# A change to a kernel

A Trainium2 kernel in Tile. Each change is traced through the code before it is run; then its result is given, and at the end why.

## The inputs

From the reference program:

~~~python
D_MODEL = 1024
BATCH = 1
SEQ = 2048
DEPTH = 1
N_HEADS_ATTN = 8
HEAD_DIM = 64
ATTN_WIDTH = N_HEADS_ATTN * HEAD_DIM
IDX_HEADS = 8
IDX_DIM = 32
TOPK_MAX = 256
Q_BLOCK = 128
CONV_WIDTH = D_MODEL - ATTN_WIDTH
CONV_GROUPS = 8
CONV_K = 3
MIX_WIDTH = ATTN_WIDTH + CONV_WIDTH
ROPE_THETA = 500000.0
ROPE_DIM = HEAD_DIM // 4
D_FF = ((-(-8 * D_MODEL // 3)) + 255) // 256 * 256
DEEPNORM_ALPHA = (2.0 * DEPTH) ** 0.25
DEEPNORM_BETA = (8.0 * DEPTH) ** -0.25
EPS = 1e-5
NEG_INF = -1e30
IN_SPLITS = (ATTN_WIDTH, HEAD_DIM, HEAD_DIM, IDX_HEADS * IDX_DIM, IDX_DIM, IDX_HEADS,
             CONV_WIDTH, CONV_WIDTH, CONV_WIDTH)
IN_COLS = sum(IN_SPLITS)
kernel_name = "hymba_dsa_shortconv_deepnorm_adaln"
_drawn_inputs = setup_inputs
def setup_inputs(seed: int = 0) -> dict:
    key = jax.random.key(seed)
    ks = jax.random.split(key, 17)
    n = jax.random.normal
    f32 = jnp.float32
    L = DEPTH
    return {
        "x": n(ks[0], (BATCH, SEQ, D_MODEL), f32),
        "c": n(ks[1], (BATCH, D_MODEL), f32),
        "w_ada": n(ks[2], (L, D_MODEL, 6 * D_MODEL), f32) * (D_MODEL ** -0.5),
        "b_ada": n(ks[3], (L, 6 * D_MODEL), f32) * 0.02,
        "w_in": n(ks[4], (L, D_MODEL, IN_COLS), f32) * (D_MODEL ** -0.5),
        "conv_w": n(ks[5], (L, CONV_K, CONV_WIDTH), f32) * (CONV_K ** -0.5),
        "attn_norm_g": 1.0 + 0.1 * n(ks[6], (L, ATTN_WIDTH), f32),
        "conv_norm_g": 1.0 + 0.1 * n(ks[7], (L, CONV_WIDTH), f32),
        "w_out": n(ks[8], (L, MIX_WIDTH, D_MODEL), f32) * (MIX_WIDTH ** -0.5) * DEEPNORM_BETA,
        "ln1_g": 1.0 + 0.1 * n(ks[9], (L, D_MODEL), f32),
        "ln1_b": 0.02 * n(ks[10], (L, D_MODEL), f32),
        "w_gate": n(ks[11], (L, D_MODEL, D_FF), f32) * (D_MODEL ** -0.5),
        "w_up": n(ks[12], (L, D_MODEL, D_FF), f32) * (D_MODEL ** -0.5),
        "w_down": n(ks[13], (L, D_FF, D_MODEL), f32) * (D_FF ** -0.5) * DEEPNORM_BETA,
        "ln2_g": 1.0 + 0.1 * n(ks[14], (L, D_MODEL), f32),
        "ln2_b": 0.02 * n(ks[15], (L, D_MODEL), f32),
    }
def setup_inputs(seed=0):
    import zlib
    import numpy as np
    out = dict(_drawn_inputs(seed))
    spreads = {}
    factors = {'conv_norm_g': 2.842, 'ln1_b': 2.831, 'ln2_b': 2.878, 'attn_norm_g': 2.959}
    for name, (base, spread) in spreads.items():
        noise = np.random.default_rng([zlib.crc32(name.encode()), seed]).standard_normal(out[name].shape)
        drawn = base * np.exp(spread * noise) if base else spread * noise
        out[name] = __import__('jax').numpy.asarray(drawn.astype(out[name].dtype))
    for name, factor in factors.items():
        out[name] = (out[name] * factor).astype(out[name].dtype)
    return out
~~~

## The kernel

This version passes the check below. Parts that the changes do not touch are left out, as marked.

~~~python
import math
from contextlib import ExitStack
from statistics import NormalDist
import numpy as np
import concourse.bass as bass
import concourse.tile as tile
from concourse import mybir
from concourse._compat import with_exitstack
F32 = mybir.dt.float32
F16 = mybir.dt.float16
BF16 = mybir.dt.bfloat16
I32 = mybir.dt.int32
# ... lines 13 to 15 left out
PSUM = bass.MemoryType.PSUM
DRAM = bass.MemoryType.DRAM
P = 128
D = 1024
S = 2048
NB = S // P
KT = D // P
NCH = 4
CH = 512
H = 8
DH = 64
# ... lines 27 to 30 left out
NF = DFF // P
NP = NF // 2
HM = (1, 2, 6, 5, 7, 3, 4)
# ... lines 34 to 37 left out
WS = 64.0
SS2 = 2.0 ** 80
WI_SCALE = float(np.float32(IH ** -0.5 * ID ** -0.5)) * SS2
# ... lines 41 to 46 stand in the diff
BG0 = 0
# ... lines 48 to 54 stand in the diff
def MDMA(nc): return nc.gpsimd.dma_start
LASTG = [(10, 1)]
VP = []
def GDMA(nc): return nc.sync.dma_start
MB = 4
PB = 5
# ... lines 61 to 81 left out
C_ID = 0
C_BLK = 128
C_MASK = 256
# ... lines 85 to 90 left out
C_IOTA = C_EXP + NB
C_DELTA = C_IOTA + 8
C_END = C_DELTA + 8
def constants():
# ... lines 95 to 97 left out
    t[:, C_BLK:C_BLK + P] = (p[:, None] // DH == p[None, :] // DH) / DH
    t[:, C_MASK:C_MASK + P] = np.where(p[None, :] > p[:, None], NEG, 0.0)
    inv = (500000.0 ** (-(np.arange(0, 16, 2) / 16))).astype(np.float32)
    ang = (np.arange(S, dtype=np.float32)[:, None] * inv[None, :]).astype(np.float64)
# ... lines 102 to 110 left out
            t[r, C_Z + b] = z
            t[r, C_SL + b] = 1.0 / (n * nd.pdf(z))
            t[r, C_N + b] = n
# ... lines 114 to 120 stand in the diff
def ties():
    return np.broadcast_to(-(np.arange(S) + 1).astype(np.float16), (P, S)).copy()
def rsqrt(V, pool, dst, src, eps):
    n = dst.shape[1]
# ... lines 125 to 128 left out
    V.tensor_scalar(v, src, eps, None, op0=ALU.add)
    V.tensor_scalar(i, v.bitcast(I32), 1, None, op0=ALU.logical_shift_right)
# ... lines 131 to 133 left out
        V.tensor_tensor(a, y, y, op=ALU.mult)
        V.tensor_tensor(a, a, v, op=ALU.mult)
        V.scalar_tensor_tensor(dst if k == 2 else y, a, 1.5, y, op0=ALU.add, op1=ALU.mult)
@with_exitstack
def body(ctx: ExitStack, tc: tile.TileContext, A, out, dbg=None, force=False):
    nc = tc.nc
    V, S_, G, T = nc.vector, nc.scalar, nc.gpsimd, nc.tensor
    dma = nc.sync.dma_start
    dbg = dbg or {}
    def dram(name, shape, dt):
        pool = ctx.enter_context(tc.tile_pool(name="d_" + name, bufs=1, space=DRAM))
        return pool.tile(shape, dt, name=name)
    qi_d = [dram(f"qi_d{b}", [P, IH * P], F16) for b in range(NB)]
    q_d = [dram(f"q_d{b}", [P, H * P], F16) for b in range(NB)]
# ... lines 148 to 150 left out
    xn_d = [dram(f"xn_d{b}", [P, D], F32) for b in range(NB)]
    h2_d = [dram(f"h2_d{b}", [P, KT * P], F32) for b in range(NB)]
    t_d = {m: dram(f"t_d{m}", [P, 2, 4, CH], F16) for m in HM[3:]}
    g_d2 = [{m: dram(f"gg_d{g}_{m}", [P, 4, NP, 2, P], F16) for m in HM} for g in range(2)]
    cp = ctx.enter_context(tc.tile_pool(name="cp", bufs=1))
    attn = ctx.enter_context(ExitStack())
    kp = attn.enter_context(tc.tile_pool(name="kp", bufs=1))
    ct = kp.tile([P, C_END], F32, name="ct")
    ident = ct[:, C_ID:C_ID + P]
    ident16 = cp.tile([P, P], F16, name="ident16")
    ones = cp.tile([P, P], F32, name="ones")
    G.memset(ones, 1.0)
    epst = cp.tile([P, 1], F32, name="epst")
    G.memset(epst, EPS)
    pp = cp.tile([P, 92], F32, name="pp")
    dma(pp, A["perpart"])
# ... lines 167 to 170 left out
    g_d = [dram(f"g_d{i}", [P, D], F32) for i in range(2)]
    k1T = kp.tile([P, S], F16, name="k1T")
    k2T = kp.tile([72, S], F16, name="k2T")
# ... lines 174 to 181 stand in the diff
    def tbank():
        return psf.tile([P, 1024], F16, tag="b", name="tb", bufs=4)
    p1 = ExitStack()
    wp = p1.enter_context(tc.tile_pool(name="wp", bufs=1))
    start = ExitStack()
    rp0 = start.enter_context(tc.tile_pool(name="rp0", bufs=1, side="right"))
    def raw(n, name):
        return rp0.tile([P, n], F32, tag="raw", name=name, bufs=RAW0)
    def split_w(dst_hi, dst_lo, w):
        S_.activation(dst_hi, w, AF.Copy, scale=WS)
        V.scalar_tensor_tensor(dst_lo, w, WS, dst_hi, op0=ALU.mult, op1=ALU.subtract)
    w1h = wp.tile([P, KT, G1N], F16, name="w1h")
    w1l = wp.tile([P, KT, G1N], F16, name="w1l")
    def load_w1(ks):
        for k in ks:
            r = raw(G1N, f"w1r{k}")
            dma(r, A["w1"][k * P:(k + 1) * P, 0:G1N])
# ... lines 199 to 202 left out
    V.tensor_scalar(th, th, 1.0, None, op0=ALU.add)
    V.reciprocal(th, th)
    V.tensor_tensor(ca, th, cc, op=ALU.mult)
    def ada_acc(j, hh):
        acc = rp0.tile([P, CH], F32, tag="ada", name=f"ada{j}{hh}", bufs=2)
        for kt in range(KT):
            w = raw(CH, f"wa{j}{hh}_{kt}")
            dma(w, A["w_ada"][kt * P:(kt + 1) * P, j * D + hh * CH:j * D + (hh + 1) * CH])
            if kt == 0:
                V.tensor_scalar(acc, w, ca[:, 0:1], 0.0, op0=ALU.mult, op1=ALU.add)
            else:
                V.scalar_tensor_tensor(acc, w, ca[:, kt:kt + 1], acc, op0=ALU.mult, op1=ALU.add)
# ... lines 215 to 219 left out
    def ada_rest():
        for j in (3, 4, 2, 5):
            for hh in range(2):
                cs = slice(j * D + hh * CH, j * D + (hh + 1) * CH)
                acc = vp.tile([P, CH], F32, tag="ada", name=f"ada{j}{hh}", bufs=1)
                for kt in range(KT):
                    w = vp.tile([P, CH], F32, tag="cr", name="wa", bufs=3)
                    dma(w, A["w_ada"][kt * P:(kt + 1) * P, cs])
                    if kt == 0:
                        G.tensor_scalar(acc, w, ca[:, 0:1], 0.0, op0=ALU.mult, op1=ALU.add)
                    else:
                        G.tensor_scalar(w, w, ca[:, kt:kt + 1], 0.0, op0=ALU.mult, op1=ALU.add)
                        G.tensor_tensor(acc, acc, w, op=ALU.add)
                    if kt % 2:
# ... lines 234 to 238 left out
                else:
                    bb = vp.tile([P, CH], F32, tag="cr", name=f"adab{j}{hh}", bufs=3)
                    dma(bb, A["b_ada"][0:1, cs].broadcast_to([P, CH]))
                    T.matmul(ps, ones, acc, start=True, stop=True)
                    V.tensor_tensor(bb, ps, bb, op=ALU.add)
                    dma(g_d[j == 5][:, hh * CH:(hh + 1) * CH], bb)
# ... lines 245 to 250 left out
    def new_h(c):
        return [hp.tile([P, KT, CH], F16, name=f"{x}{c}") for x in ("hi", "lo")]
    def make_h(c):
        hi, lo = new_h(c)
        for k in range(KT):
            r = wp.tile([P, CH], F32, tag="xr", name=f"xr{c}_{k}", bufs=XR)
            dma(r, A["xT"][k * P:(k + 1) * P, c * CH:(c + 1) * CH])
            modulate(r, k)
# ... lines 259 to 264 stand in the diff
        load_w1(ks)
        for j, dst in ((0, sh1[hh]), (1, sc1[hh])):
            pa = psf.tile([P, 1024], F32, tag="x", name="pa", bufs=2)
            ada_col(pa, ada_acc(j, hh), j, hh * 4, 4, dst, float(j))
        for k in ks:
            r = raw(CH, f"xr0_{k}")
            dma(r, A["xT"][k * P:(k + 1) * P, 0:CH])
            modulate(r, k)
            hi, lo = hts[0]
            S_.activation(hi[:, k], r, AF.Copy)
            (V if k % 2 else G).tensor_tensor(lo[:, k], r, hi[:, k], op=ALU.subtract)
# ... lines 276 to 281 stand in the diff
            for a, b in ((hi, wh), (hi, wl), (lo, wh)):
                T.matmul(ps, a[:, k, tsl], b[:, k, wsl], start=n == 0, stop=n == 3 * KT - 1)
                n += 1
    start.close()
    tks = ExitStack()
    tk = tks.enter_context(tc.tile_pool(name="tk", bufs=1, side="right", reuse_waits="tile"))
    tb_ = front.enter_context(tc.tile_pool(name="tb_", bufs=1, side="right", reuse_waits="tile"))
    tie = tb_.tile([P, S], F16, name="tie")
    dma(tie, A["ties"])
    kiT = tb_.tile([P, S], F16, name="kiT")
    wis = tb_.tile([P, NB, IH], F32, name="wis")
    def rope(E, pool, t16, nh, b):
        cosb = ct[:, C_ROPE_C + b * 16:C_ROPE_C + (b + 1) * 16].unsqueeze(1).broadcast_to([P, nh, 16])
        sinb = ct[:, C_ROPE_S + b * 16:C_ROPE_S + (b + 1) * 16].unsqueeze(1).broadcast_to([P, nh, 16])
# ... lines 296 to 299 left out
        E.tensor_tensor(t16[:, :, 0:8], ra[:, :, 0:8], rb[:, :, 8:16], op=ALU.subtract)
        E.tensor_tensor(t16[:, :, 8:16], ra[:, :, 8:16], rb[:, :, 0:8], op=ALU.add)
    def proj1(b):
        hi, lo = hts[b // 4]
        tsl = slice((b % 4) * P, (b % 4 + 1) * P)
        bsl = slice(b * P, (b + 1) * P)
        ps = bank()
        project(ps[:, 0:G1N], hi, lo, tsl, w1h, w1l, slice(0, G1N))
        t1 = wp.tile([P, G1N], F32, tag="t1", name=f"t1_{b}", bufs=2)
        S_.activation(t1, ps[:, 0:G1N], AF.Copy, scale=1.0 / WS)
        R = t1[:, 0:320].rearrange("p (h d) -> p h d", d=32)
        rope(getattr(nc, ROPE1), wp, R[:, :, 0:16], 10, b)
# ... lines 312 to 314 left out
        kb = R[:, 8:9].broadcast_to([P, 2, ID])
        V.tensor_copy(kd[:, :, 0], kb)
        V.tensor_tensor(kd[:, :, 1], kb, kd[:, :, 0], op=ALU.subtract)
        kk = t1[:, 288:352]
        k1 = ks[:, 128:256].rearrange("p (u d) -> p u d", u=2)
        V.tensor_copy(k1, kk.unsqueeze(1).broadcast_to([P, 2, DH]))
        V.tensor_tensor(ks[:, 256:320], kk, ks[:, 128:192], op=ALU.subtract)
        G.memset(ks[:, 320:328], 1.0)
# ... lines 323 to 325 left out
        for _ in range(SKEW):
# ... lines 327 to 351 left out
        ps = bank()
# ... lines 353 to 366 left out
        ps = psf.tile([P, 1024], F32, tag="x", name="xs", bufs=2)
# ... lines 368 to 391 left out
    def topk(blocks, scs):
# ... lines 393 to 411 left out
        tcur, lo, hi = sm("tc", 2), sm("lo", 2), sm("hi", 2)
# ... lines 413 to 417 left out
        V.tensor_tensor(a, sd, cst(C_Z), op=ALU.mult)
        V.tensor_tensor(t, a, mu, op=ALU.add)
# ... lines 420 to 494 left out
    early = len(GROUPS)
# ... lines 496 to 569 left out
        for _ in range(n):
# ... lines 571 to 579 left out
        live = []
# ... lines 581 to 593 left out
    wqp = p4.enter_context(tc.tile_pool(name="wqp", bufs=1, side="right", reuse_waits="tile"))
# ... lines 595 to 608 left out
    wca = p2.enter_context(tc.tile_pool(name="wca", bufs=1, reuse_waits="tile"))
# ... lines 610 to 618 left out
    qp = p3.enter_context(tc.tile_pool(name="qp", reuse_waits="tile", bufs=1))
    wcs = []
    for i in run_jobs([projq(b, *hts[b // 4]) for b in range(NB)], QPULL):
        if i == 4:
            wcs.append(load_wc(0, wca, lambda: qp.tile([P, CH], F32, tag="qr", name="qr", bufs=3)))
    p3.close()
    p4.close()
    vp = p2.enter_context(tc.tile_pool(name="vp", reuse_waits="tile", bufs=1))
# ... lines 627 to 630 left out
    def conv(c, t, hi, lo, wh, wl):
        pss = []
        for j in (1, 2, 0):
# ... lines 634 to 643 left out
            if j == 2:
                u = cv("u", F32, CH + 2)
                G.tensor_copy(u[:, 0:2], halo[:, t])
                V.scalar_tensor_tensor(u[:, 2:], ps, 1.0 / WS, g, op0=ALU.mult, op1=ALU.mult)
                G.tensor_copy(halo[:, t], u[:, CH:])
# ... lines 649 to 657 left out
        T.matmul(pv, ct[:, C_BLK:C_BLK + P], g, start=True, stop=True)
        S_.activation(g, pv, AF.Ln, bias=epst)
        S_.activation(g, g, AF.Exp, scale=-0.5)
        G.tensor_tensor(y, y, g, op=ALU.mult)
# ... lines 662 to 664 left out
        G.tensor_tensor(m[:, :, 1], y4, m[:, :, 0], op=ALU.subtract)
# ... lines 666 to 668 left out
    for t in range(4):
        for c in range(NCH):
            if c == 1 and t < 3:
                wcs.append(load_wc(t + 1, wca if t % 2 else vp, lambda: vp.tile([P, CH], F32, tag="cr", name="cr", bufs=3)))
            g = conv(c, t, *hts[c], *wcs[t])
            for j in range(3):
                next(g)
                if j == 0 and prev is not None:
                    for _ in prev:
                        pass
                pull(YPULL)
                next(ada, None)
            prev = g
    for _ in prev:
        pass
    for _ in ada:
        pass
# ... lines 686 to 707 stand in the diff
                    wol = ap.tile([P, KT, D], F16, name="wol")
                G.tensor_scalar(r, r, nrmg[:, k:k + 1], 0.0, op0=ALU.mult, op1=ALU.add)
                G.tensor_tensor(r, r, g1b, op=ALU.mult)
                split_w(woh[:, k], wol[:, k], r)
            V.tensor_tensor(sa, ln1g, sc2e, op=ALU.mult)
            V.tensor_tensor(sb, ln1b, sc2e, op=ALU.mult)
            V.tensor_tensor(sb, sb, sh2e, op=ALU.add)
# ... lines 715 to 725 stand in the diff
                if b:
                    G.memset(u[:, 0:P], 0.0)
                G.tensor_copy(u[:, b * P:n_all], u01)
            return qst, q2, u
        def maxima(b, qst, q2, u):
            n_all = (b + 1) * P
            nck = (n_all + 511) // 512
            mp = ap.tile([P, H, 4], F32, tag="mp", name=f"mp{b}", bufs=2)
            for h in range(H):
                for j in range(nck):
                    w = min(512, n_all - j * 512)
                    ps = mbank()
                    T.matmul(ps[:, 0:w], qst[:, h], k1T[:, j * 512:j * 512 + w], start=True, stop=True)
# ... lines 739 to 743 left out
            G.memset(mx[:, 0:64], 0.0)
            if nck > 1:
                V.tensor_reduce(mx[:, 64:72], mp[:, :, 0:nck], axis=AX.X, op=ALU.max)
            else:
# ... lines 748 to 756 stand in the diff
            parts = []
            for g in range(2):
                hs = slice(g * 4, g * 4 + 4)
                pl_ = psa.tile([P, CH], F32, tag="l", name="l", bufs=LB)
# ... lines 761 to 772 stand in the diff
            for h in range(H):
                g, hh = h // 4, h % 4
                ph, pr = parts[g]
                o = po[:, g, hh * 65:hh * 65 + 65]
                lhs = ph[:, hh * P:(hh + 1) * P]
                T.matmul(o, lhs, vst[:, kt, 64:129], start=kt == 0 and hh == 0, stop=False)
# ... lines 779 to 788 stand in the diff
            V.tensor_tensor(ms[:, 1], o3[:, :, 64], o3[:, :, 64], op=ALU.mult)
# ... lines 790 to 796 stand in the diff
            yield
# ... lines 798 to 805 stand in the diff
            yield
            z = ap.tile([P, D], F32, tag="z", name=f"z{b}", bufs=1)
            st = ap.tile([P, 2, 6], F32, tag="st", name=f"st{b}", bufs=2)
            for hh in range(2):
# ... lines 810 to 812 left out
                for k in (4, 5, 6, 7, 0, 1, 2, 3):
                    hi = ah[:, k] if k < 4 else mc[:, k - 4, 0]
                    lo = al[:, k] if k < 4 else mc[:, k - 4, 1]
                    for a, w in ((hi, woh), (hi, wol), (lo, woh)):
# ... lines 817 to 826 left out
            V.tensor_scalar(z, z, mv[:, 0:1], rs, op0=ALU.subtract, op1=ALU.mult)
            dma(xn_d[b], z)
# ... lines 829 to 831 left out
            for hh in range(2):
                ps = mbank()
                for k in range(4):
                    T.transpose(ps[:, k * P:(k + 1) * P], z[:, (hh * 4 + k) * P:(hh * 4 + k + 1) * P], ident)
                for k in range(4):
                    kk = hh * 4 + k
                    S_.activation(h2[:, kk], ps[:, k * P:(k + 1) * P], AF.Identity, scale=sa[:, kk:kk + 1],
                                  bias=sb[:, kk:kk + 1])
                yield
# ... lines 841 to 846 stand in the diff
                    next(job[0])
                    n -= 1
                    job[1] -= 1
                except StopIteration:
                    job[0] = None
        steps = [(p, b, kt) for p, b in enumerate(ORDER) for kt in range(b + 1)]
        held, peaks, tiles_, outs_, mixes = {}, {}, {}, {}, []
        def peak(p):
            if p < NB:
                b = ORDER[p]
                while background is not None and any(b in g for g in LATE) and b not in settled:
                    next(background)
# ... lines 859 to 912 stand in the diff
        for _ in range(FILL[0]):
            next(fill, None)
        advance(mixes[0], TAIL)
        for _ in range(FILL[1]):
            next(fill, None)
        advance(mixes[0], 999)
        for _ in fill:
            pass
# ... lines 921 to 939 stand in the diff
    temps = Ring("t", [P, CH], F32)
    prods = Ring("th", [P, CH], F32)
    outs = Ring("st", [P, 4, 2, P], F16)
    def left(E, a, y, m):
        if m == 6:
            E.tensor_tensor(a[0], a[0], a[2], op=ALU.subtract)
            E.tensor_tensor(y, a[3], a[0], op=ALU.subtract)
            return y
        if m == 5:
            E.tensor_tensor(a[2], a[2], a[3], op=ALU.add)
        if m == 3:
            E.tensor_tensor(a[1], a[1], y, op=ALU.subtract)
        return a[{1: 0, 7: 0, 2: 1, 3: 1, 5: 2, 4: 3}[m]]
    def right(E, b, y, m):
        if m == 7:
            E.tensor_tensor(y, b[3], b[1], op=ALU.subtract)
            return y
        if m == 5:
            E.tensor_tensor(b[1], b[1], b[0], op=ALU.subtract)
        if m == 6:
            E.tensor_tensor(b[0], y, b[0], op=ALU.add)
        if m == 4:
            E.tensor_tensor(b[2], b[2], b[0], op=ALU.subtract)
        return b[{1: 0, 6: 0, 5: 1, 2: 2, 4: 2, 3: 3}[m]]
    RIGHT = (1, 7, 5, 6, 2, 4, 3)
    MATS = ("wg", "wu")
    def raw_w(mat, p, r, hh):
# ... lines 967 to 1000 stand in the diff
            yield
    HT = [{}, {}]
    def prep_h(grp):
        for i in range(4):
            b = []
            for k in range(2):
                for t in range(2):
                    x = raws(f"hr{grp}{i}{t}{k}")
                    dma(x, h2_d[grp * 8 + t * 4 + i][:, k * CH:(k + 1) * CH])
                    b.append(x)
            y = sums(f"yh{grp}{i}")
            for m in RIGHT:
                x = right(G, b, y, m)
                kept = HT[grp].get(m)
                if kept is None:
                    o = outs(f"ht{grp}{i}_{m}").rearrange("p a x t -> p (a x t)").rearrange("p (x n) -> p x n", x=2)
                    hi, lo = o[:, 0], o[:, 1]
                else:
                    hi, lo = (kept[:, z, i].rearrange("p k t -> p (k t)") for z in range(2))
                S_.activation(hi, x, AF.Copy)
                V.tensor_tensor(lo, x, hi, op=ALU.subtract)
                if kept is None:
                    dma(t_d[m][:, :, i], o)
                yield
    def held_h(pool, grp, ms):
        for m in ms:
            HT[grp][m] = pool.tile([P, 2, 4, 4, P], F16, name=f"h{grp}_{m}")
    fe = [None]
    early_h = [None]
    W0 = {}
    def after_late():
# ... lines 1032 to 1038 stand in the diff
            for _ in late[0]:
                pass
            tks.close()
            fe[0] = ff.enter_context(tc.tile_pool(name="fe", bufs=1, side="right", reuse_waits="tile"))
            for r, n in ((wring, 8), (raws, 6), (sums, 2), (temps, 2), (prods, 1), (outs, 2)):
                r.add(fe[0], n)
            early_h[0] = ff.enter_context(ExitStack())
            pool = early_h[0].enter_context(tc.tile_pool(name="feh", bufs=1, side="right", reuse_waits="tile"))
            held_h(pool, 0, HM[:3])
# ... lines 1048 to 1053 left out
    def gated(dst, y, x):
        if x == 0:
            S_.activation(dst, y, AF.Tanh, scale=0.5 / WS)
# ... lines 1057 to 1075 stand in the diff
        x4 = x.rearrange("p (a t) -> p a t", t=P)
# ... lines 1077 to 1097 stand in the diff
                    V.tensor_tensor(u[x], ps, u[x], op=ALU.add)
                else:
                    y = v[x] if m == 3 else u[x]
                    V.tensor_tensor(y, ps, y, op=ALU.add)
                gated(gm, y, x)
                yield
            if m == 7:
                g[3] = gm
                put_g(p, grp, 4, gm)
            if m == 3:
                g[2] = gm
                y2 = sums(f"yg{grp}{p}")
                for q in (6, 7, 5):
                    put_g(p, grp, q, left(V if (p, grp) in LASTG else G, g, y2, q))
            if m == 4:
                g[1] = gm
                for q in (2, 3):
# ... lines 1115 to 1129 stand in the diff
        V.tensor_reduce(fl, fx, axis=AX.X, op=ALU.add)
        pf = bank_()
        T.matmul(pf[0:1, 0:1], fl, ones[:, 0:1], start=True, stop=True)
        V.tensor_scalar(fi, pf[0:1, 0:1], 1.0 if force else 0.0, 1.0, op0=ALU.add, op1=ALU.min)
        yield from head(bank_)
    tc_ = tks.enter_context(tc.tile_pool(name="tc_", bufs=1, side="right", reuse_waits="tile"))
    late[0] = late_topk(tc_)
    ahead = after_late()
    attention(ahead, at_block, unsettled)
# ... lines 1139 to 1145 stand in the diff
            for _ in head(lambda: ps2.tile([P, CH], F32, tag="f", name="f", bufs=4)):
                pass
    attn.close()
    psb = ctx.enter_context(tc.tile_pool(name="psb", reuse_waits="tile", bufs=1, space=PSUM))
# ... lines 1150 to 1165 stand in the diff
    def wd_slots(R):
        for n in range(24):
            yield R.tile([P, 2, CH], F16, name=f"wdr{n}")
        for n in range(8):
            yield wring(f"wdw{n}")
        for n in range(2):
            yield outs(f"wdt{n}").rearrange("p a x t -> p (a x t)").rearrange("p (x n) -> p x n", x=2)
        n = 0
        while True:
            yield fo[0].tile([P, 2, CH], F16, name=f"wdo{n}")
            n += 1
    def prep_wd():
        R = ff.enter_context(tc.tile_pool(name="fw", bufs=1, side="right", reuse_waits="tile"))
        gpool[0] = R
        slots = wd_slots(R)
        for p in range(NP):
            b = []
            for r in range(2):
                for hh in range(2):
                    x = raws(f"wd{p}_{r}{hh}")
                    dma(x, A["wd"][2 * p + r][:, hh * CH:(hh + 1) * CH])
                    b.append(x)
            y = sums(f"yd{p}")
            for m in RIGHT:
                x = right(V if p in VP else G, b, y, m)
                w = next(slots)
# ... lines 1192 to 1195 left out
    fo = [None]
    gpool = [None]
    pwd = prep_wd()
# ... lines 1199 to 1218 stand in the diff
                    pass
            if p == NP - 1 and grp == 0:
# ... lines 1221 to 1232 stand in the diff
                                 ("l2b", A["ln2_b"], None), ("g2b", g_d[1], None)):
            rows[name] = []
            for hh in range(2):
                t_ = prods("l1g0") if (name, hh) == ("l1g", 0) else fo[0].tile([P, CH], F32, name=f"{name}{hh}")
                dma(t_, src[0:1, hh * CH:(hh + 1) * CH].broadcast_to([P, CH]))
                if scale is not None:
                    V.tensor_scalar(t_, t_, scale, None, op0=ALU.mult)
                rows[name].append(t_)
    def second_norm(b, z, st):
# ... lines 1242 to 1247 left out
        for hh in range(2):
# ... lines 1249 to 1251 left out
            (V if b == NB - 1 else G).tensor_tensor(z[hh], z[hh], rows["l2b"][hh], op=ALU.add)
            dma(out[b * P:(b + 1) * P, ns], z[hh])
    PIECES = ((0, 4), (4, 8), (8, 11))
    def down(q, m, ps, p0, p1_):
        g = gpool[0].tile([P, 4, 2, P], F16, tag="gi", name=f"gi{q}_{m}{p0}", bufs=4)[:, 0:p1_ - p0]
        dma(g, g_d2[q // 4][m][:, q % 4, p0:p1_])
        for p in range(p0, p1_):
            while (HM[-1], p) not in wd_tiles or (HM[-2], p) not in wd_tiles:
                next(pwd)
            for n, (x, y) in enumerate(((0, 0), (0, 1), (1, 0))):
                T.matmul(ps, g[:, p - p0, x], wd_tiles[m, p][:, y], start=p == 0 and n == 0,
                         stop=p == NP - 1 and n == 2)
    for q in range(8):
        blocks = (q // 4 * 8 + q % 4, q // 4 * 8 + q % 4 + 4)
        banks = {}
        if q == 0:
            banks = {m: fbank() for m in HM}
            for piece in PIECES:
                for m in HM:
                    down(q, m, banks[m], *piece)
            load_rows()
        z = [raws(f"z{q}{k}") for k in range(4)]
        u = temps(f"du{q}")
        sts = [fo[0].tile([P, 2, 6], F32, tag="st6", name=f"fst{b}", bufs=3) for b in blocks]
        for m in HM:
# ... lines 1277 to 1289 left out
            if k is not None:
                b, hh = blocks[k // 2], k % 2
                E = V if (q, m) == (7, 4) else G
# ... lines 1293 to 1301 left out
def general_topk(tc, A, s_d, u_d):
    nc = tc.nc
    V, G, dma = nc.vector, nc.gpsimd, nc.sync.dma_start
    with tc.tile_pool(name="gp", bufs=2) as gp:
# ... lines 1306 to 1371 left out
~~~

## The check

Each version is built for the chip and then run in the instruction-level simulator with its race detector on. The run must end, and the outputs must be finite and agree with the reference within bounds. A version can fail by a data race, a semaphore race, a deadlock, NaN or inf, wrong values, a read of memory that it has not written, or a refusal by the build. The simulator fills memory that was never written with NaN and refuses most reads of bytes that still belong to an earlier tile. Tile gives a tile its slot at its first write; tiles of one tag take their slots in the order in which the code first writes them, while other ready work may be reordered; a deadlock over slots is found when the kernel is built. The race detector takes semaphore waits and drains, with what follows from them, as order. Queue order serves between TensorE's matmuls and transposes, except in the row-tile case below; on another engine it does not order a compute instruction's write after an earlier compute instruction's read, whatever the distance. It also counts as data races, when nothing orders them, two engines on one PSUM bank and 32-partition quadrant, reads included; two matmuls from different row tiles of one tiling mode into one bank and quadrant; and two Pool instructions in which different Q7 cores both read or both write the same 16 partitions, the cores being counted from each operand's start partition. A wait on an engine's compute instruction covers its earlier compute instructions. Most reads of SBUF or PSUM bytes last written under another tensor's name are refused, padding included.

## Change 1, to the kernel above

~~~diff
--- before.py
+++ after.py
@@ -41,6 +41,13 @@
 TGT = 252.0
 NITER = 9
 SKEW = 1
+I4S = False
+DVB = ()
+DVK = 0
+PW = PV = PF = PM = None
+BGP = None
+MXP = 400
+QN = 8
 GROUPS = [(2, 3, 4, 5), (6, 7, 8), (9, 10)]
 LATE = [(11, 12, 13), (14, 15)]
 BG = 1
@@ -48,7 +55,7 @@
 TAIL = 10
 HEAD = 2
 FILL = [2, 1]
-ORDER = [2, 4, 7, 0, 10, 1, 9, 3, 8, 5, 6, 11, 12, 13, 14, 15]
+ORDER = [2, 4, 7, 0, 10, 1, 9, 3, 8, 5, 6, 11, 13, 12, 15, 14]
 KEEP = 3
 LAG = 2
 LB = 2
@@ -114,7 +121,7 @@
     t[:, C_EXP:C_EXP + NB] = (np.arange(NB) + 1) * P - TOPK
     t[:, C_IOTA:C_IOTA + 8] = np.arange(1, 9)
     for r in range(8):
-        t[64 + r, C_DELTA + r] = 1.0
+        t[64 + r, C_DELTA + r] = -1.0
     return t
 def bits():
     return np.broadcast_to((1 << np.arange(30, -1, -1)).astype(np.int32), (P, 31)).copy()
@@ -174,8 +181,8 @@
     vst = kp.tile([P, NB, 129], F16, name="vst")
     flag = kp.tile([P, NB], F32, name="flag")
     front = ExitStack()
-    hp = front.enter_context(tc.tile_pool(name="hp", bufs=1))
-    psf = front.enter_context(tc.tile_pool(name="psf", bufs=1, space=PSUM))
+    hp = front.enter_context(tc.tile_pool(reuse_waits="tile", name="hp", bufs=1))
+    psf = front.enter_context(tc.tile_pool(reuse_waits="tile", name="psf", bufs=1, space=PSUM))
     ca = cp.tile([P, KT], F32, name="ca")
     def bank():
         return psf.tile([P, CH], F32, tag="b", name="b", bufs=4)
@@ -259,6 +266,9 @@
             S_.activation(hi[:, k], r, AF.Copy)
             G.tensor_tensor(lo[:, k], r, hi[:, k], op=ALU.subtract)
         return hi, lo
+    i1 = kp.tile([P, P], BF16, name="i1")
+    i4 = i1.unsqueeze(1).broadcast_to([P, 4, P])
+    u01 = kp.tile([P, P], BF16, name="u01")
     hts = [new_h(0)]
     for hh in range(2):
         ks = range(hh * 4, hh * 4 + 4)
@@ -276,6 +286,8 @@
         if hh == 0:
             dma(ct, A["const"])
             V.tensor_copy(ident16, ident)
+            G.tensor_copy(i1, ident)
+            G.tensor_copy(u01, ct[:, C_MASK:C_MASK + P])
     def project(ps, hi, lo, tsl, wh, wl, wsl):
         n = 0
         for k in range(KT):
@@ -686,22 +698,41 @@
     pull(100000)
     p2.close()
     front.close()
-    def attention(background=None, at_block=None, at_end=None):
-        at = ExitStack()
+    class Ring:
+        def __init__(self, tag, shape, dt):
+            self.tag, self.shape, self.dt, self.slots, self.i = tag, shape, dt, [], 0
+        def add(self, pool, n):
+            self.i = len(self.slots)
+            self.slots += [(pool, n)] * n
+        def drop(self, pool):
+            self.slots = [x for x in self.slots if x[0] is not pool]
+            self.i = 0
+        def __call__(self, name):
+            pool, n = self.slots[self.i % len(self.slots)]
+            self.i += 1
+            return pool.tile(self.shape, self.dt, tag=self.tag, name=name, bufs=n)
+    def attention(background=None, at_block=None, at_end=None, slim=False):
+        keep, lag, pb_, look, two, three = (1, 0, 1, 0, 1, 1) if slim else (KEEP, LAG, PB, 2, 2, 3)
+        at, aw = ExitStack(), ExitStack()
         ap = at.enter_context(tc.tile_pool(name="ap", reuse_waits="tile", bufs=1))
+        aq = [None]
+        qsts, q2s, uas = Ring("qst", [P, H, P], F16), Ring("q2", [72, H, P], F16), Ring("ua", [P, S], BF16)
+        for r in (qsts, q2s, uas):
+            r.add(ap, 1)
+        def open_aq():
+            aq[0] = aw.enter_context(tc.tile_pool(name="aq", reuse_waits="tile", bufs=1))
+            if look:
+                for r in (qsts, q2s, uas):
+                    r.add(aq[0], look)
         psa = at.enter_context(tc.tile_pool(name="psa", reuse_waits="tile", bufs=1, space=PSUM))
         psm = at.enter_context(tc.tile_pool(name="psm", reuse_waits="tile", bufs=1, space=PSUM))
         def mbank():
             return psm.tile([P, CH], F32, tag="m", name="m", bufs=MB)
-        i4 = ap.tile([P, 4, P], BF16, name="i4")
-        V.tensor_copy(i4, ident.unsqueeze(1).broadcast_to([P, 4, P]))
-        u01 = ap.tile([P, P], BF16, name="u01")
-        V.tensor_copy(u01, ct[:, C_MASK:C_MASK + P])
         def out_weights():
             g1b = ap.tile([P, D], F32, tag="z", name="g1b", bufs=1)
             dma(g1b, g_d[0])
             for k in range(KT):
-                r = ap.tile([P, D], F32, tag="x", name="wr", bufs=KEEP)
+                r = ap.tile([P, D], F32, tag="x", name="wr", bufs=keep)
                 dma(r, A["w_out"][k * P:(k + 1) * P])
                 if k == 0:
                     woh = ap.tile([P, KT, D], F16, name="woh")
@@ -715,11 +746,11 @@
             return woh, wol
         def loads(b):
             n_all = (b + 1) * P
-            qst = ap.tile([P, H, P], F16, tag="qst", name=f"qst{b}", bufs=3)
+            qst = qsts(f"qst{b}")
             dma(qst.rearrange("p h t -> p (h t)"), q_d[b])
-            q2 = ap.tile([72, H, P], F16, tag="q2", name=f"q2_{b}", bufs=3)
+            q2 = q2s(f"q2_{b}")
             dma(q2[0:64].rearrange("p h t -> p (h t)"), q_d[b][0:64])
-            u = ap.tile([P, S], BF16, tag="ua", name=f"ua{b}", bufs=3)
+            u = uas(f"ua{b}")
             if b >= 2:
                 dma(u[:, 0:n_all], u_d[b - 2])
             else:
@@ -748,9 +779,9 @@
                 V.tensor_copy(mx[:, 64:72], mp[:, :, 0])
             pm = mbank()
             T.transpose(pm[0:72, 0:P], mx, ident)
-            for h in range(H):
-                V.tensor_scalar(q2[64:72, h], pm[64:72, 0:P], ct[64:72, C_DELTA + h:C_DELTA + h + 1], -1.0,
-                                op0=ALU.mult, op1=ALU.mult)
+            for h in range(0, H, QN):
+                V.tensor_tensor(q2[64:72, h:h + QN], pm[64:72, 0:P].unsqueeze(1).broadcast_to([8, QN, P]),
+                                ct[64:72, C_DELTA + h:C_DELTA + h + QN].unsqueeze(2).broadcast_to([8, QN, P]), op=ALU.mult)
             yield
         def weigh(b, kt, qst, q2, u):
             ksl = slice(kt * P, (kt + 1) * P)
@@ -761,12 +792,12 @@
                 T.matmul(pl_, k1T[:, ksl], qst[:, hs], start=True, stop=False)
                 T.matmul(pl_, u[:, ksl], i4, start=False, stop=False)
                 T.matmul(pl_, k2T[:, ksl], q2[:, hs], start=False, stop=True)
-                p32 = ap.tile([P, CH], F32, tag="p32", name="p32", bufs=PB)
-                ph = ap.tile([P, CH], F16, tag="ph", name="ph", bufs=2 * LAG + 2)
-                pr = ap.tile([P, CH], F16, tag="pr", name="pr", bufs=2 * LAG + 2)
+                p32 = aq[0].tile([P, CH], F32, tag="p32", name="p32", bufs=pb_)
+                ph = aq[0].tile([P, CH], F16, tag="ph", name="ph", bufs=2 * lag + 2)
+                pr = aq[0].tile([P, CH], F16, tag="pr", name="pr", bufs=2 * lag + 2)
                 S_.activation(p32, pl_, AF.Exp, scale=DH ** -0.5)
                 S_.activation(ph, p32, AF.Copy)
-                G.tensor_tensor(pr, p32, ph, op=ALU.subtract)
+                (V if g and b in DVB and kt >= DVK else G).tensor_tensor(pr, p32, ph, op=ALU.subtract)
                 parts.append((ph, pr))
             return parts
         def values(b, kt, po, *parts):
@@ -779,10 +810,10 @@
                 T.matmul(o[:, 0:64], lhs, vst[:, kt, 0:64], start=False, stop=False)
                 T.matmul(o, pr[:, hh * P:(hh + 1) * P], vst[:, kt, 64:129], start=False, stop=kt == b and hh == 3)
         def finish(b, po):
-            ov = ap.tile([P, 2, 4, 65], F32, tag="ov", name=f"ov{b}", bufs=2)
+            ov = aq[0].tile([P, 2, 4, 65], F32, tag="ov", name=f"ov{b}", bufs=two)
             S_.activation(ov, po[:, :, 0:260].rearrange("p g (h d) -> p g h d", d=65), AF.Copy)
             o3 = ov.rearrange("p g h d -> p (g h) d")
-            sq = ap.tile([P, H, DH], F32, tag="asq", name=f"asq{b}", bufs=1)
+            sq = aq[0].tile([P, H, DH], F32, tag="asq", name=f"asq{b}", bufs=1)
             V.tensor_tensor(sq, o3[:, :, 0:64], o3[:, :, 0:64], op=ALU.mult)
             ms = ap.tile([P, 2, H], F32, tag="ms", name=f"ms{b}", bufs=2)
             V.tensor_reduce(ms[:, 0], sq, axis=AX.X, op=ALU.add)
@@ -790,7 +821,7 @@
             V.scalar_tensor_tensor(ms[:, 0], ms[:, 1], EPS * DH, ms[:, 0], op0=ALU.mult, op1=ALU.add)
             V.tensor_scalar(ms[:, 1], ms[:, 0], 1.0 / DH, None, op0=ALU.mult)
             rsqrt(V, ap, ms[:, 0], ms[:, 1], 0.0)
-            on = ap.tile([P, H, DH], F32, tag="on", name=f"on{b}", bufs=3)
+            on = ap.tile([P, H, DH], F32, tag="on", name=f"on{b}", bufs=three)
             V.tensor_tensor(on, o3[:, :, 0:64], ms[:, 0].unsqueeze(2).broadcast_to([P, H, DH]), op=ALU.mult)
             return on
         def mix(b, on, x, mc):
@@ -798,8 +829,8 @@
             pt = mbank()
             for k in range(4):
                 T.transpose(pt[:, k * P:(k + 1) * P], on[:, 2 * k:2 * k + 2].rearrange("p h d -> p (h d)"), ident)
-            ah = ap.tile([P, 4, P], F16, tag="ah", name=f"ah{b}", bufs=2)
-            al = ap.tile([P, 4, P], F16, tag="al", name=f"al{b}", bufs=2)
+            ah = ap.tile([P, 4, P], F16, tag="ah", name=f"ah{b}", bufs=two)
+            al = ap.tile([P, 4, P], F16, tag="al", name=f"al{b}", bufs=two)
             p4 = pt.rearrange("p (k t) -> p k t", t=P)
             S_.activation(ah, p4, AF.Copy)
             V.tensor_tensor(al, p4, ah, op=ALU.subtract)
@@ -841,6 +872,14 @@
             dma(h2_d[b], h2.rearrange("p k t -> p (k t)"))
             yield
         MIXN = 15
+        def at_(x):
+            return ExitStack() if x is None else tc.high_priority(offset=x)
+        def urgent(job, n):
+            if MXP is None:
+                advance(job, n)
+            else:
+                with tc.high_priority(offset=MXP):
+                    advance(job, n)
         def advance(job, n):
             while n > 0 and job[0] is not None:
                 try:
@@ -859,54 +898,67 @@
                 held[p] = loads(b)
                 peaks[p] = [maxima(b, *held[p]), H * ((b + 4) // 4) + 1]
         peak(0)
-        advance(peaks[0], 999)
-        peak(1)
+        urgent(peaks[0], 999)
         sa = ap.tile([P, KT], F32, name="sa")
         sb = ap.tile([P, KT], F32, name="sb")
         woh, wol = out_weights()
-        for i in range(len(steps) + LAG):
+        open_aq()
+        if look:
+            peak(1)
+        for i in range(len(steps) + lag):
             if i < len(steps):
                 p, b, kt = steps[i]
                 left = b - kt
                 if kt == 0:
-                    while mixes and mixes[0][2] <= p - KEEP:
+                    while mixes and mixes[0][2] <= p - keep:
                         advance(mixes.pop(0), 999)
-                    peak(p + 2)
-                    advance(peaks.pop(p), 999)
+                    if look or p:
+                        peak(p + look)
+                    urgent(peaks.pop(p), 999)
                     if at_block is not None:
                         at_block(p)
-                    mc = ap.tile([P, 4, 2, P], F16, tag="mc", name=f"mc{b}", bufs=KEEP)
+                    mc = ap.tile([P, 4, 2, P], F16, tag="mc", name=f"mc{b}", bufs=keep)
                     dma(mc, m_d[b // 4][:, b % 4])
-                    x = ap.tile([P, D], F32, tag="x", name=f"x{b}", bufs=KEEP)
+                    x = ap.tile([P, D], F32, tag="x", name=f"x{b}", bufs=keep)
                     dma(x, A["x"][b * P:(b + 1) * P])
                     outs_[p] = x, mc
-                tiles_[i] = weigh(b, kt, *held[p])
-            if i >= LAG:
-                pp_, pb, pk = steps[i - LAG]
+                with at_(PW):
+                    tiles_[i] = weigh(b, kt, *held[p])
+            if i >= lag:
+                pp_, pb, pk = steps[i - lag]
                 if pk == 0:
                     po = psa.tile([P, 2, CH], F32, tag="o", name=f"o{pb}", bufs=1)
-                values(pb, pk, po, *tiles_.pop(i - LAG))
+                with at_(PV):
+                    values(pb, pk, po, *tiles_.pop(i - lag))
                 if pk == pb:
                     held.pop(pp_)
-                    mixes.append([mix(pb, finish(pb, po), *outs_.pop(pp_)), MIXN, pp_])
+                    with at_(PF):
+                        on_ = finish(pb, po)
+                    mixes.append([mix(pb, on_, *outs_.pop(pp_)), MIXN, pp_])
             if i < len(steps):
                 if background is not None and i >= BG0:
                     for _ in range(BG):
-                        next(background, None)
+                        if BGP is None:
+                            next(background, None)
+                        else:
+                            with tc.high_priority(offset=BGP):
+                                next(background, None)
                 near, far = peaks.get(p + 1), peaks.get(p + 2)
                 if near is not None:
                     n = -(-near[1] // max(left - EARLY, 1))
                     if far is not None:
                         n = max(n, -(-(near[1] + far[1]) // max(left + ORDER[p + 1] - EARLY, 1)))
                     k = min(n, near[1]) if near[0] is not None else 0
-                    advance(near, k)
+                    urgent(near, k)
                     if far is not None and n > k:
-                        advance(far, n - k)
+                        urgent(far, n - k)
                 for _ in range(MIXR[min(len(mixes), 3)]):
                     if mixes:
-                        advance(mixes[0], 1)
+                        with at_(PM):
+                            advance(mixes[0], 1)
                         if mixes[0][0] is None:
                             mixes.pop(0)
+        aw.close()
         fill = at_end(mbank) if at_end is not None else iter(())
         while len(mixes) > 1:
             advance(mixes.pop(0), 999)
@@ -921,19 +973,6 @@
         at.close()
     late = [None]
     ff = ctx.enter_context(ExitStack())
-    class Ring:
-        def __init__(self, tag, shape, dt):
-            self.tag, self.shape, self.dt, self.slots, self.i = tag, shape, dt, [], 0
-        def add(self, pool, n):
-            self.i = len(self.slots)
-            self.slots += [(pool, n)] * n
-        def drop(self, pool):
-            self.slots = [x for x in self.slots if x[0] is not pool]
-            self.i = 0
-        def __call__(self, name):
-            pool, n = self.slots[self.i % len(self.slots)]
-            self.i += 1
-            return pool.tile(self.shape, self.dt, tag=self.tag, name=name, bufs=n)
     wring = Ring("w", [P, 2, CH], F16)
     raws = Ring("fr", [P, CH], F32)
     sums = Ring("ws", [P, CH], F32)
@@ -967,34 +1006,24 @@
         t = raws(f"{mat}{p}_{r}{hh}")
         dma(t, A[mat][2 * p + r][:, hh * CH:(hh + 1) * CH])
         return t
-    def prep_w(p, W, ops, early=True):
-        R = {}
+    BLOCKS = ((0, 0), (0, 1), (1, 0), (1, 1))
+    def prep_w(p, W, ops=HM, first=BLOCKS, then={}):
+        R, Y = {}, {}
         def load(r, hh):
             for mat in MATS:
                 R[mat, r, hh] = raw_w(mat, p, r, hh)
-        if early is None:
-            load(0, 1)
-            load(0, 0)
-            load(1, 0)
-        elif early is True:
-            for r, hh in ((0, 0), (0, 1), (1, 0), (1, 1)):
-                load(r, hh)
-        else:
-            for m, r, hh in ((5, 0, 0), (7, 1, 0), (3, 1, 1), (4, 0, 1)):
-                early(m)
-                load(r, hh)
+        for rh in first:
+            load(*rh)
         yield
-        Y = {}
         for m in HM:
-            if m == 6 and early is None:
-                load(1, 1)
+            if m in then:
+                load(*then[m])
             for mat in MATS:
-                if m == 6:
+                if m == 6 and len(ops) > 1:
                     Y[mat] = sums(f"y{mat}{p}")
-                if m not in ops and m != 6:
+                elif m not in ops:
                     continue
-                a = [R.get((mat, r, hh)) for r in range(2) for hh in range(2)]
-                x = left(G, a, Y.get(mat), m)
+                x = left(G, [R.get((mat, *rh)) for rh in BLOCKS], Y.get(mat), m)
                 if m in ops:
                     W[mat, m] = w = wring(f"w{mat}{p}_{m}")
                     split_w(w[:, 0], w[:, 1], x)
@@ -1032,7 +1061,7 @@
         yield from late[0]
         while fe[0] is None:
             yield
-        yield from prep_w(0, W0, (1, 2, 6, 5), early=None)
+        yield from prep_w(0, W0, (1, 2, 6, 5), ((0, 1), (0, 0), (1, 0)), {6: (1, 1)})
         yield from prep_h(0)
     def at_block(p):
         if p == NB - 3:
@@ -1057,19 +1086,22 @@
             V.scalar_tensor_tensor(dst, dst, 1.0, y, op0=ALU.add, op1=ALU.mult)
         else:
             V.scalar_tensor_tensor(dst, dst, 0.5 / WS / WS, y, op0=ALU.mult, op1=ALU.mult)
-    def hidden1(bank_, W, h, u, g11, space):
-        for m in HM[:3]:
+    def hidden1(bank_, W, h, u, v, g11, space):
+        for m in HM[:4]:
             for x, mat in enumerate(MATS):
                 ps = bank_()
                 multiply(ps, W[mat, m], h[m])
                 if m == 1:
                     S_.activation(u[x], ps, AF.Copy)
                 elif m == 2:
-                    c = space(x)
+                    c = space("c", x)
                     V.tensor_tensor(c, ps, u[x], op=ALU.add)
                     gated(g11, c, x)
+                elif m == 6:
+                    V.tensor_tensor(u[x], ps, u[x], op=ALU.add)
                 else:
-                    V.tensor_tensor(u[x], ps, u[x], op=ALU.add)
+                    v[x] = space("v", x)
+                    V.tensor_tensor(v[x], ps, u[x], op=ALU.add)
                 yield
     def put_g(p, grp, m, x):
         o = outs(f"go{grp}{p}_{m}")
@@ -1077,21 +1109,14 @@
         S_.activation(o[:, :, 0], x4, AF.Copy)
         (V if (p, grp) in LASTG else G).tensor_tensor(o[:, :, 1], x4, o[:, :, 0], op=ALU.subtract)
         GDMA(nc)(g_d2[grp][m][:, :, p], o)
-    def hidden2(bank_, W, h, u, g11, p, grp):
-        v = {}
+    def hidden2(bank_, W, h, u, v, g11, p, grp):
         g = [g11, None, None, None]
         put_g(p, grp, 1, g11)
-        for m in HM[3:]:
-            if m != 5:
-                gm = prods(f"g{grp}{p}_{m}")
+        for m in HM[4:]:
+            gm = prods(f"g{grp}{p}_{m}")
             for x, mat in enumerate(MATS):
                 ps = bank_()
                 multiply(ps, W[mat, m], h[m])
-                if m == 5:
-                    v[x] = temps(f"v{grp}{p}_{x}")
-                    V.tensor_tensor(v[x], ps, u[x], op=ALU.add)
-                    yield
-                    continue
                 if m == 7:
                     y = temps(f"c{grp}{p}_{x}")
                     V.tensor_tensor(y, ps, v[x], op=ALU.add)
@@ -1115,15 +1140,26 @@
                     put_g(p, grp, q, left(V if (p, grp) in LASTG else G, g, y2, q))
     heads = {}
     def head(bank_):
-        if "u" not in heads:
-            heads["u"] = [temps(f"u{x}") for x in range(2)]
-            heads["g"] = prods("g11")
-            heads["x"] = sums("x11")
-        yield from hidden1(bank_, W0, HT[0], heads["u"], heads["g"], lambda x: heads["x"])
+        yield from hidden1(bank_, W0, HT[0], heads["u"], heads["v"], heads["g"],
+                           lambda k, x: heads["x"] if k == "c" else heads["v"][x])
     fi = cp.tile([1, 1], I32, name="fi")
+    few_s = ff.enter_context(ExitStack())
     def unsettled(bank_):
         for _ in ahead:
             pass
+        heads["u"] = [temps(f"u{x}") for x in range(2)]
+        heads["g"] = prods("g11")
+        held_h(early_h[0].enter_context(tc.tile_pool(name="fel", bufs=1, side="right", reuse_waits="tile")), 0, HM[3:])
+        few = few_s.enter_context(tc.tile_pool(name="few", bufs=1, side="right", reuse_waits="tile"))
+        heads["v"] = [few.tile([P, CH], F32, name=f"v{x}") for x in range(2)]
+        wring.add(few, 4)
+        for m in HM[3:]:
+            dma(HT[0][m].rearrange("p x a k t -> p (x a k t)"), t_d[m].rearrange("p x a n -> p (x a n)"))
+        for _ in prep_w(0, W0, (7, 3), ((0, 0), (1, 0), (1, 1)), {3: (0, 1)}):
+            pass
+        heads["x"] = sums("x11")
+        return flags(bank_)
+    def flags(bank_):
         fl = cp.tile([P, 1], F32, name="fl")
         fx = cp.tile([P, NB - 2], F32, name="fx")
         V.tensor_tensor(fx, flag[:, 2:], ct[:, C_EXP + 2:C_EXP + NB], op=ALU.not_equal)
@@ -1139,7 +1175,7 @@
     rv = nc.values_load(fi[0:1, 0:1], min_val=0, max_val=1)
     with tc.If(rv > 0):
         general_topk(tc, A, s_d, u_d)
-        attention()
+        attention(slim=True)
         for _ in prep_h(0):
             pass
         with tc.tile_pool(name="ps2", bufs=1, space=PSUM) as ps2:
@@ -1150,16 +1186,11 @@
     def fbank():
         return psb.tile([P, CH], F32, tag="f", name="f", bufs=8)
     hid = ExitStack()
-    late_h = early_h[0].enter_context(tc.tile_pool(name="fel", bufs=1, side="right", reuse_waits="tile"))
-    held_h(late_h, 0, HM[3:])
     fp = hid.enter_context(tc.tile_pool(name="fp", reuse_waits="tile", bufs=1))
     held_h(fp, 1, HM)
-    extra = ((wring, 6), (raws, 2), (sums, 2), (temps, 6), (prods, 4), (outs, 4))
-    for r, n in extra:
+    for r, n in ((wring, 2), (raws, 2), (sums, 2), (temps, 4), (prods, 4), (outs, 4)):
         r.add(fp, n)
-    def load_t(m):
-        dma(HT[0][m].rearrange("p x a k t -> p (x a k t)"), t_d[m].rearrange("p x a n -> p (x a n)"))
-    for _ in prep_w(0, W0, (7, 3, 4), load_t):
+    for _ in prep_w(0, W0, (4,), ((1, 1),)):
         pass
     Ws = W0
     wd_tiles = {}
@@ -1199,20 +1230,20 @@
     second = prep_h(1)
     for p in range(NP):
         nxt = {}
-        pw = prep_w(p + 1, nxt, HM) if p + 1 < NP else iter(())
+        pw = prep_w(p + 1, nxt) if p + 1 < NP else iter(())
         for grp in range(2):
             if p == 0 and grp == 0:
-                u, g11 = heads["u"], heads["g"]
+                u, v, g11 = heads["u"], heads["v"], heads["g"]
             else:
-                u = [temps(f"u{grp}{p}_{x}") for x in range(2)]
+                u, v = [temps(f"u{grp}{p}_{x}") for x in range(2)], {}
                 g11 = prods(f"g11_{grp}{p}")
-                for i, _ in enumerate(hidden1(fbank, Ws, HT[grp], u, g11, lambda x: temps(f"c11{grp}{p}_{x}"))):
+                for i, _ in enumerate(hidden1(fbank, Ws, HT[grp], u, v, g11, lambda k, x: temps(f"{k}h{grp}{p}_{x}"))):
                     if grp == 1 and i % 2:
                         if i == 1:
                             next(pw, None)
                         next(pw, None)
-            for i, _ in enumerate(hidden2(fbank, Ws, HT[grp], u, g11, p, grp)):
-                if grp == 1 and i % 2:
+            for i, _ in enumerate(hidden2(fbank, Ws, HT[grp], u, v, g11, p, grp)):
+                if grp == 1 and i % 2 and p:
                     next(pw, None)
             if p == 0 and grp == 0:
                 for _ in second:
@@ -1221,12 +1252,18 @@
                 early_h[0].close()
                 for _ in range(24):
                     next(pwd)
+        if p == 0:
+            few_s.close()
+            fq = hid.enter_context(tc.tile_pool(name="fq", reuse_waits="tile", bufs=1))
+            wring.slots[8:12] = [(fq, 4)] * 4
+            temps.add(fq, 2)
         for _ in pw:
             pass
         Ws = nxt
     hid.close()
-    for r, _ in extra:
+    for r in (wring, raws, sums, temps, prods, outs):
         r.drop(fp)
+        r.drop(fq)
     fo[0] = ctx.enter_context(tc.tile_pool(name="fo", reuse_waits="tile", bufs=1))
     def load_rows():
         for name, src, scale in (("l1g", A["ln1_g"], ALPHA * WS), ("l1b", A["ln1_b"], ALPHA * WS), ("l2g", A["ln2_g"], None),
~~~

### Trace

1. The diff, in its order.
- Constants: adds `QN`, `MXP`, `I4S` and others. `ORDER` swaps 12/13 and 14/15. `C_DELTA` becomes -1.
- `hp` and `psf` gain `reuse_waits`.
- `i1` and `u01` move to `kp` and are written at `hh == 0`; `i4` becomes a zero-step view.
- `Ring` moves up. `attention` gains `slim`, a pool `aq`, and rings for tags `qst`, `q2`, `ua`.
- `maxima` uses one `tensor_tensor` over [8, 8, 128].
- `p32`, `ph`, `pr`, `ov`, `asq` go to `aq`; priorities are raised; `aw.close()` follows the loop.
- `prep_w` is reparametrised.
- `hidden1` takes m=5, `hidden2` keeps 7, 3, 4.
- `unsettled` opens `fel` and `few`, loads t_d and prepares m=7,3.
- Ring extras: `temps` gets 4 in `fp` instead of 6, `wring` 2 instead of 6. After p=0, `few` closes and `fq` adds 2 `temps` and takes 4 `wring` places.

2. `maxima`: the operands are `pm[64:72]` (PSUM), `ct[64:72]` and `q2[64:72]`, all starting at partition 64. There is one PSUM tensor input, which the Trainium skill's PSUM page allows on VectorE. Plane h is max times -1 at row 64+h and zero elsewhere, the same values as before. With `QN = 8` the loop runs once and fills h=0..7.

3. `i1`, `u01`: are they written before a read? `dma(ct, ...)` comes first, then the two Pool copies, then attention reads them. `kp` lives until `attn.close()`, after both attention calls. The zero-step view is only a moving operand with partition dim 0 intact. Closed.

4. Attention rings: `add(ap,1)` gives i=0; `peak(0)` takes `ap`; `open_aq` sets i=1 and three places. Peaks 1 and 2 take `aq`, and peak 3, issued at p=1, returns to `ap`. All `weigh` calls of p=0 are traced by then. A middle trip, peak 7 at p=5, takes `aq` for the tiles of peak 4, whose weighing is over. `values` reads only `ph`, `pr` and `vst`. At `aw.close()` the last `finish` has run, and `on`, `x`, `mc`, `ah`, `al` are in `ap`. Sound.

5. Slim: look=0, lag=0, keep=1. At p=0 the peak is already held; at p=1 `peak(1)` follows all weighing of p=0. `mixes` of p-1 is drained before the one `x` and `mc` are taken again. Two `ph` and two `pr` serve the two parts of one step. Sound.

6. `wring`: does any W1 tile land in `few` before that closes? The `fe` places are 0..7, taken by W0 m=1,2,6,5. `few` is 8..11, W0 m=7,3. `fp` is 12,13, W0 m=4. In p=0, grp=1, `hidden1` yields eight times and gives pw five nexts (two at i=1, one each at 3,5,7): loads, then m=1,2,6,5, which are calls 14..21, places 0..7. `and p` stops further nexts. The rest run after places 8..11 have become `fq`. Each reused tile's last matmul is already traced. No tile of W1 is in `few`.

7. `HT[0]` for m=7,3,5,4 is loaded by DMA from `t_d` in `unsettled`, after `ahead` is exhausted, so `prep_h(0)` has written those. `heads["v"]` in `few` is first written by `hidden1` and last read in p=0, grp=0, before `few_s.close()`. Closed.

8. `temps`: six places now serve p=0. How many does one (grp,p) call? `u` 2, `c` 2 at m=2, `v` 2 at m=5, `y` 2 at m=7: eight calls. Positions by hand:
- `temps` gets (fe,2), i=0. `heads["u"]` takes 0,1.
- `add(fp,4)` sets i=2; places are fe,fe,fp,fp,fp,fp.
- p=0, grp=0: `u` and `v` come from heads, so only the m=7 `y` calls, at 2,3. `prep_w`, `prep_h`, `put_g` and `gated` call no `temps`. i=4.
- p=0, grp=1: `u` 4,5 (fp); `c` 0,1 (fe); `v` 2,3 (fp); m=7 `y` at 4,5 (fp).
`temps.add(fq, 2)` stands after the grp loop, so it comes too late for this pass.

9. Who holds the four `fp` slots of tag `t` when `y` of x=0 is first written? The earlier grp=0 `y` tiles are finished and gave theirs to others, leaving u0, u1, v0, v1. `c` occupied `fe` and its freed slots are in another pool. `V.tensor_tensor(y, ps, v[x])` reads v0, so v0 cannot be released before it. v1 is still needed by the x=1 `y`. u0 and u1 are read again at m=4 through `y = v[x] if m == 3 else u[x]` and `gated(gm, y, x)`.

10. Could the scheduler run the m=4 work first and free u0? The bank count permits it: m=7,3,4 need six of eight banks. The u updates at m=7 and m=4 do not read `y`. But `gated` writes `gm` from `prods`. Its places: fe,fp,fp,fp,fp; heads 0; grp=0 takes 1,2,3; grp=1 takes g11 4, g7 0, g3 1, g4 2. g3 and g4 are both of tag `th` in `fp`, so g4 is first written after g3. g3's first write is the tanh of v0 after `V.tensor_tensor(y, ps, y)` on v0, which must follow the m=7 read of v0, and that is the very instruction waiting for a slot. So the chain is: y0 needs a u or v slot; u0 needs gated m=4; g4 needs g3; g3 needs the v0 update; that needs y0. u1 closes the same way, since its last read fills the same g4.

11. Is this resolved by the old count? Previously `temps` had 2+6=8: grp=1 took u 6,7, c 0,1, v 2,3, y 4,5, with six `fp` slots for u, v and y. From p=1 the new ring has eight as well: u in fq 6,7, y in fp 4,5. Only p=0, grp=1 is short.

12. Others: the drops of `fp` and `fq` leave eight `fe` places for the `wdw` tiles. `few` closes above `fel` on the right, in stack order. Space totals cannot be formed from the printed lines.

13. Weighing: the numerics, the wring rotation and attention hold on the printed lines. The slot cycle on `fp`'s `t` tag does not depend on run timing and is met when the kernel is scheduled, before any simulated access. The forecast is a deadlock over slots found at the build; the remaining doubt is how strictly first writes within tag `th` keep their order.

Verdict before the run: it deadlocks (chance of passing: 12 in 100).

### Result

The version deadlocked.

~~~text
DeadlockException: Deadlock detected!
Tile wwg2_1_30296 (needed by I-30297, InstActivation from kernel.py::198) is waiting for a slot of tag 'w' of pool 'fe' (bufs=8); all of that tag's slots are held by wwg1_1_29714, wwg1_2_29753, wwg1_5_29830, wwg1_6_29790, wwu1_1_29717, wwu1_2_29756, wwu1_5_29834, wwu1_6_29796.
Tile c10_0_29855 (needed by I-29856, InstTensorTensor from kernel.py::1122) is waiting for a slot of tag 't' of pool 'fp' (bufs=4); all of that tag's slots are held by u10_0_29667, u10_1_29668, vh10_0_29812, vh10_1_29827.
Tile wg3_00_30858 (needed by I-30859, InstDMACopy from kernel.py::1007) is waiting for a slot of tag 'fr' of pool 'fe' (bufs=6); all of that tag's slots are held by wg2_00_30280, wg2_01_30284, wg2_10_30288, wu2_00_30282, wu2_01_30286, wu2_10_30290.
Tile wg3_11_30870 (needed by I-30871, InstDMACopy from kernel.py::1007) is waiting for a slot of tag 'fr' of pool 'fp' (bufs=2); all of that tag's slots are held by wg2_11_30292, wu2_11_30294.
Tile wwg2_4_30557 (needed by I-30558, InstActivation from kernel.py::198) is waiting for a slot of tag 'w' of pool 'fp' (bufs=2); all of that tag's slots are held by wwg1_4_29988, wwu1_4_29991.
Tile f_30121 (needed by I-30122, InstMatmult from kernel.py::1081) is waiting for a slot of tag 'f' (without tag= or offset=, a tile's tag is its name) of pool 'psb' (bufs=8); all of that tag's slots are held by f_29842, f_29860, f_29882, f_29898, f_29930, f_29946, f_30086, f_30101.
If the tiles on a line above must be live at the same time, raise bufs= for their tag or give some of them another tag.
  line 1405, in kernel: with tile.TileContext(nc, schedule_with_timeline_sim=True) as tc:
~~~

## Trying a fix

Steps 8 to 10 of the trace found this. The line for `c10_0_29855` is that cycle: `temps` in `fp` (bufs=4) is held by `u10_0`, `u10_1`, `vh10_0`, `vh10_1`. Two more places are needed; `heads["v"]` is idle and `few` open until grp=1 ends.

~~~diff
--- before.py
+++ after.py
@@ -1238,5 +1238,7 @@
                 u, v = [temps(f"u{grp}{p}_{x}") for x in range(2)], {}
                 g11 = prods(f"g11_{grp}{p}")
-                for i, _ in enumerate(hidden1(fbank, Ws, HT[grp], u, v, g11, lambda k, x: temps(f"{k}h{grp}{p}_{x}"))):
+                def space(k, x):
+                    return heads["v"][x] if k == "v" and p == 0 else temps(f"{k}h{grp}{p}_{x}")
+                for i, _ in enumerate(hidden1(fbank, Ws, HT[grp], u, v, g11, space)):
                     if grp == 1 and i % 2:
                         if i == 1:
~~~

In p=0, grp=1, u now takes places 4,5, c 0,1 and y 2,3, so the four `fp` slots hold only u and y. No space is added. The second write of `heads["v"]` waits for grp=0's reads, and `fq` for its last use. From p=1 eight places serve eight calls. A fault hidden by the build stop, in attention or the `If` branch, remains the risk. Chance of passing: 76 in 100.

The patched version passed the check.

The pass confirms that four `fp` slots of tag `t` suffice once group 1's v tiles leave them, and the check found no second fault behind the build stop; the patched version was not run on a chip. The patch cures the fault and adds no tile. The patch frees two places, but one more slot would already break this cycle, since the x=0 `y` is last read by its own `gated` and then leaves its slot to the x=1 `y`. It changes what is waited for: group 1's v now waits for group 0's last reads of `heads["v"]`, and any `fq` tile placed on those bytes waits for group 1's.

## Why change 1 failed

The deciding rule is Tile's, and the check states its first half: tiles of one tag take their slots in the order of their first writes, and a slot frees only after its tile's last access. A ring cannot get past a write that itself reads a holder when every other holder waits on that write. Before the change `(temps, 6)` in `extra` gave `fp` two slots each for u, v and y.

On a chip. The build stops while the instructions are being ordered, so no program exists and nothing reaches a chip.

The trace in hindsight. The forecast of a deadlock was right. Steps 8 and 9 decided it, and their place numbers match the printed holders. Step 10's "six of eight banks" fits the message: the ids place `f_29842` to `f_29946` as the six banks of m=7,3,4, likely with `f_30086` and `f_30101` for the next p. Step 6's places fit too: m=1,2,6,5 in `fe`, m=4 in `fp`. Step 11's later count of eight holds in the patched version. The doubt left in step 13, the order within `th`, is not settled by the result: the build did stop but never lists `th`. Step 12 left the space sum unformed; the patched version adds no tile and was built, so the change's pools fit.

To carry over. When a change cuts a ring's slots and adds them back in a later pool, run the ring index through the iteration before the late `add`, pool by pool, and ask which holder can free before the waiting write.
